# A change to a kernel

A Trainium2 kernel in Tile for eight cores. Each change is traced through the code before it is run; then its result is given, and at the end why.

## The inputs

From the reference program:

~~~python
D_MODEL = 2048
BATCH = 1
SEQ = 256
DEPTH = 1
GRID_W = 64
CTX_LEN = 256
RET_HEADS = 8
RET_DK = 128
RET_DV = 128
RET_CHUNK = 128
RET_W = RET_HEADS * RET_DV
MLA_HEADS = 8
MLA_Q_LORA = 512
MLA_KV_LORA = 256
MLA_NOPE = 128
MLA_ROPE = 64
MLA_DV = 128
MLA_W = MLA_HEADS * MLA_DV
Q_BLOCK = 128
MIX_W = RET_W + MLA_W
IN_SIZES = (RET_HEADS * RET_DK, RET_HEADS * RET_DK, RET_W, RET_W, MLA_Q_LORA, MLA_KV_LORA, MLA_ROPE)
IN_W = sum(IN_SIZES)
N_GROUPS = 4
EXPERTS_PER_GROUP = 8
TOP_K = 2
D_EXPERT = 512
ROPE_BASE = 10000.0
EPS = 1e-6
DEEPNORM_ALPHA = (2.0 * DEPTH) ** 0.25
DEEPNORM_BETA = (8.0 * DEPTH) ** -0.25
F32 = jnp.float32
kernel_name = 'hybrid_retention_mla_hmoe_diffusion_block'
~~~

The reference program's inputs, by name, type and shape, before any split over the cores:

~~~text
x: bfloat16 [1, 256, 2048]
c: bfloat16 [1, 2048]
ctx: bfloat16 [1, 256, 2048]
c_ctx: bfloat16 [2048]
w_ada: bfloat16 [1, 2048, 12288]
b_ada: bfloat16 [1, 12288]
w_in: bfloat16 [1, 2048, 4928]
ret_decay: bfloat16 [1, 2, 8]
ret_gn_w: bfloat16 [1, 1024]
mla_q_norm: bfloat16 [1, 512]
mla_kv_norm: bfloat16 [1, 256]
w_uq: bfloat16 [1, 512, 1536]
w_ukv: bfloat16 [1, 256, 2048]
w_o: bfloat16 [1, 2048, 2048]
ln1_w: bfloat16 [1, 2048]
ln1_b: bfloat16 [1, 2048]
router_group_w: bfloat16 [1, 2048, 4]
router_group_b: bfloat16 [1, 4]
router_expert_w: bfloat16 [1, 4, 2048, 8]
router_expert_b: bfloat16 [1, 4, 8]
expert_w_gate: bfloat16 [1, 4, 8, 2048, 512]
expert_w_up: bfloat16 [1, 4, 8, 2048, 512]
expert_w_down: bfloat16 [1, 4, 8, 512, 2048]
ln2_w: bfloat16 [1, 2048]
ln2_b: bfloat16 [1, 2048]
~~~

## The kernel

This version passes the check below. Parts that the changes do not touch are left out, as marked.

~~~python
import numpy as np
from concourse import mybir
from contextlib import ExitStack
import concourse.bass as bass
from concourse.kernels.custom_comms.mesh import (
    tile_mesh_allgather_device as allgather, tile_mesh_alltoall_device as alltoall)
from concourse.replica_groups import get_cc_xor_peer_info
G = [list(range(8))]
ALL = ("core_a", "core_b", "hbm")
BF, F16, F32 = mybir.dt.bfloat16, mybir.dt.float16, mybir.dt.float32
AF = mybir.ActivationFunctionType
OP = mybir.AluOpType
EPS = 1e-6
ALPHA = 2.0 ** 0.25
D = 2048
C = 64
RING = 20
RING2 = 7
FETCH = (10, 1, 9, 2, 48)
def input_shard_spec():
    ex = (None, ("core_a", "core_b"), "hbm", None, None)
    return {
        "expert_w_gate": ex, "expert_w_up": ex, "expert_w_down": ex,
        "w_uq": (None, None, ALL), "w_ukv": (None, None, ALL),
        "ret_decay": (None, None, ALL), "ret_gn_w": (None, ALL),
    }
def rope_tables():
    pos = np.arange(256)
    rows, cols = pos // 64, pos % 64
    def table(width):
        half = width // 2
        fr = 10000.0 ** (-np.arange(0, half, 2, dtype=np.float32) / half)
        cs, sn = [], []
        for p in (rows, cols):
            a = p[:, None].astype(np.float32) * fr[None].astype(np.float32)
            cs += [np.cos(a)]
            sn += [np.sin(a)]
        return np.concatenate(cs, 1), np.concatenate(sn, 1)
    c1, s1 = table(128)
    c2, s2 = table(64)
    t = np.concatenate([c1, s1, c2, s2], 1).astype(np.float32)
    return np.ascontiguousarray(t.reshape(2, 128, 192).transpose(1, 0, 2))
def kernel(tc, ins, outs):
    nc = tc.nc
    V, A, P, T, S = nc.vector, nc.scalar, nc.gpsimd, nc.tensor, nc.sync
# ... lines 46 to 55 left out
    for th in range(2):
# ... lines 57 to 68 left out
    c_rope = nc.inline_tensor(rope_tables(), name="c_rope")
    with ExitStack() as top:
        sb = top.enter_context(tc.sbuf_pool(name="sb", bufs=1))
        psp = top.enter_context(tc.psum_pool(name="ps", bufs=8))
        top.enter_context(tc.manual_schedule())
        pha, phb, ph2, phr = ExitStack(), ExitStack(), ExitStack(), ExitStack()
        right = bass.opposite_side(nc.default_side)
        pa = pha.enter_context(tc.sbuf_pool(name="pa", bufs=1))
        p1 = phb.enter_context(tc.sbuf_pool(name="p1", bufs=1, side=right))
        def ps(dt=F32):
            return psp.tile([128, 512 if dt == F32 else 1024], dt, name="ps", tag="ps")
        def warm(n):
            for _ in range(n):
                w_ = ps()
                T.matmul(out=w_[:], lhsT=id16, rhs=k16[:, 0:512], start=True, stop=True)
        bulk = []
        small = []
        def load(o, i, ahead=3, after=None):
            ins_ = S.dma_start(out=o, in_=i)
            if len(bulk) >= ahead:
                tc.add_manual_dep(ins_.ins, bulk[-ahead].ins.name, mybir.DependencyInfo(
                    mybir.DependencyClass.Sync, mybir.DependencyReason.DATA), reason="pace")
            if after is not None:
                tc.add_manual_dep(ins_.ins, after.ins.name, mybir.DependencyInfo(
# ... lines 93 to 98 left out
        def load_ada(pool, part, after=None):
            ts = []
            for hf in range(2):
                t = (pool.tile([128, 8, 256], BF, name="ada%d%d" % (part, hf), offset=4096 * (1 + 2 * part + hf)) if pool is pa
                     else wtile([128, 8, 256]))
                src = ins["w_ada"][0, :, bass.ds(pid * 256 + 2048 * part, 256)].rearrange("(p k) c -> p k c", p=128)
                load(t[:], src[:, 8 * hf:8 * hf + 8, :], after=None if hf else after)
                ts.append(t)
            return ts
        xc = pa.tile([64, 2048], BF, name="xc", offset=0)
        cc = sb.tile([128, 2, 16], BF, name="cc")
        k16 = sb.tile([128, 512], F16, name="k16")
        sel = sb.tile([32, 15, 128], F16, name="csel")
        ropec = p1.tile([128, 2, 192], F32, name="ropec")
        brow = sb.tile([6, 256], BF, name="brow")
# ... lines 114 to 122 left out
        wlx = pa.tile([128, 16, 104], BF, name="wlx", offset=45056)
        load(wlx[:], i=ins["w_in"][0, :, bass.ds(pid * 104 + 4096, 104)].rearrange("(k p) c -> p k c", p=128))
        wlc = pa.tile([128, 16, 40], BF, name="wlc", offset=48384)
        load(wlc[:], ins["w_in"][0, :, bass.ds(pid * 40 + 4608, 40)].rearrange("(k p) c -> p k c", p=128))
        wuq = p1.tile([128, 4, 192], BF, name="wuq")
        load(wuq[:], ins["w_uq"][0].rearrange("(p k) c -> p k c", p=128))
        wukv = p1.tile([128, 2, 256], BF, name="wukv")
# ... lines 130 to 133 left out
        mhalf = sb.tile([128, 8], F32, name="mhalf")
        P.memset(mhalf[:], -0.5)
        dec = p1.tile([128, 2], BF, name="dec")
        P.dma_start(out=dec[:], in_=ins["ret_decay"].rearrange("a b c -> a (b c)").broadcast_to([128, 2]))
        nrm = p1.tile([128, 6], BF, name="nrm")
        P.dma_start(out=nrm[:, 0:4], in_=ins["mla_q_norm"][0].rearrange("(p k) -> p k", p=128))
        P.dma_start(out=nrm[:, 4:6], in_=ins["mla_kv_norm"][0].rearrange("(p k) -> p k", p=128))
        P.dma_start(out=sel[:], in_=c_sel[:, :, :])
        P.dma_start(out=ropec[:], in_=c_rope[:, :, :])
        one16 = sb.tile([128, 128], F16, name="one16")
        P.memset(one16[:], 1.0)
        dmat = p1.tile([128, 512], F32, name="dmat")
        P.iota(dmat[:].rearrange("p (a b) -> p a b", a=2), pattern=[[-128, 2], [1, 256]], base=0, channel_multiplier=-1,
               allow_small_or_imprecise_dtypes=True)
        def rstd(o, var_eps, n):
            P.tensor_tensor(out=o, in0=var_eps, in1=mhalf[:o.shape[0], 0:n], op=OP.pow)
        KS = 128.0 ** -0.5
        dd, dm = [], []
        dmm = p1.tile([128, 2, 512], F32, name="dmm", tag="dmm")
        for sgn in (0, 1):
            a_ = p1.tile([128, 512], F32, name="dd%d" % sgn, tag="pe%d" % sgn)
# ... lines 155 to 159 left out
        lg = p1.tile([128, 6], F32, name="lg")
        V.scalar_tensor_tensor(out=lg[:, 0:2], in0=dec[:], scalar=-1.0, in1=dec[:], op0=OP.mult, op1=OP.min)
        A.activation(out=lg[:, 2:4], in_=lg[:, 0:2], func=AF.Exp)
        A.activation(out=lg[:, 2:4], in_=lg[:, 2:4], func=AF.Ln, bias=1.0)
        sc = pa.tile([128, 2, 16], F32, name="sc", offset=26784)
        sth = pa.tile([128, 2, 16], F32, name="sth", offset=26912)
        sh = sb.tile([128, 16, 2, 2], F16, name="sh")
        A.activation(out=sth[:], in_=cc[:], func=AF.Tanh, scale=0.5)
        st6 = pa.tile([64, 4, 6], F32, name="st6", offset=26624)
        for j in range(4):
            V.bn_stats(out=st6[:, j, :], in_=xc[:, 512 * j:512 * j + 512])
        mv = pa.tile([64, 4], F32, name="mv", offset=26752)
        V.bn_aggr(out=mv[:, 0:2], in_=st6[:])
        V.tensor_scalar(out=mv[:, 1:2], in0=mv[:, 1:2], scalar1=EPS, scalar2=None, op0=OP.add)
        rstd(mv[:, 2:3], mv[:, 1:2], 1)
        xn = pa.tile([64, 2048], F16, name="xn", offset=20480)
        xto = pa.tile([128, 16, 64], F16, name="xto", offset=24576)
# ... lines 177 to 188 left out
        xtg = pa.tile([128, 8, 16, 64], F16, name="xtg", offset=28672)
        V.scalar_tensor_tensor(out=sc[:], in0=sth[:], scalar=1.0, in1=cc[:], op0=OP.add, op1=OP.mult)
        V.tensor_scalar(out=sc[:], in0=sc[:], scalar1=0.5, scalar2=None, op0=OP.mult)
        V.tensor_copy(sh[:, :, 0, :].rearrange("p k s -> p s k"), sc[:])
        V.tensor_tensor(out=sh[:, :, 1, :].rearrange("p k s -> p s k"), in0=sc[:],
                        in1=sh[:, :, 0, :].rearrange("p k s -> p s k"), op=OP.subtract)
        V.tensor_scalar(out=lg[:, 0:2], in0=dec[:], scalar1=0.0, scalar2=None, op0=OP.min)
        V.tensor_tensor(out=lg[:, 0:2], in0=lg[:, 0:2], in1=lg[:, 2:4], op=OP.subtract)
        nlg = p1.tile([128, 4], F32, name="nlg")
        V.tensor_scalar(out=nlg[:, 0:1], in0=lg[:, 1:2], scalar1=-1.0, scalar2=None, op0=OP.mult)
        V.tensor_scalar(out=nlg[:, 2:4], in0=lg[:, 0:2], scalar1=256.0, scalar2=None, op0=OP.mult)
        dk = p1.tile([128, 4, 256], F32, name="dk")
# ... lines 201 to 203 left out
        dtmp = p1.tile([128, 512], F32, name="dtmp")
        A.activation(out=dkc, in_=dmat[:], func=AF.Exp, scale=lg[:, 0:1], bias=nlg[:, 2:3])
        A.activation(out=dtmp[:], in_=dmat[:], func=AF.Exp, scale=nlg[:, 0:1], bias=nlg[:, 3:4])
        id32 = sb.tile([128, 128], F32, name="id32")
        blk32 = sb.tile([128, 128], F32, name="blk32")
# ... lines 209 to 211 left out
        for h in range(2):
            T.matmul(out=pb_[:, 6 * h:6 * h + 6], lhsT=brow[:, 128 * h:128 * h + 128], rhs=id16[:6, :6], start=True, stop=True)
        bcol = sb.tile([128, 6, 2], F32, name="bcol")
        V.tensor_copy(bcol[:].rearrange("p j h -> p h j"), pb_[:, 0:12].rearrange("p (h j) -> p h j", h=2))
        def ada_mm(dst, ts, h, n):
            for k in range(16):
                T.matmul(out=dst, lhsT=ts[k // 8][:, k % 8, 128 * h:128 * h + 128],
                         rhs=sh[:, k, :, 0:n], start=k == 0, stop=k == 15)
        mo = pa.tile([128, 2, 2, 2], F32, name="mo", offset=27040)
# ... lines 221 to 230 left out
        modg = pa.tile([128, 8, 2, 2, 2], F32, name="modg", offset=50944)
# ... lines 232 to 242 left out
        xa = sb.tile([128, 512], F32, name="xa")
        A.activation(out=xa[:], in_=px[:], func=AF.Copy, scale=ALPHA)
        win = pa.tile([128, 16, 512], BF, name="win", offset=53248)
        def load_win(hf, after):
            for j, c0 in enumerate((par * 1024 + pair * 256 + 1024, par * 3072 + pair * 256)):
                load(after=after, o=win[:, 8 * hf:8 * hf + 8, 256 * j:256 * j + 256],
                     i=ins["w_in"][0, 1024 * hf:1024 * hf + 1024, bass.ds(c0, 256)].rearrange("(k p) c -> p k c", p=128))
        load_win(0, mo_in)
        xm = pa.tile([128, 16, 2, 256], F16, name="xm", offset=69632)
# ... lines 252 to 261 left out
                    (V if e_ == "V" else P).tensor_scalar(out=o_, in0=i_, scalar1=scl, scalar2=shf, op0=OP.mult, op1=OP.add)
        rope = p1.tile([128, 2, 384], F32, name="rope")
        for th in range(2):
            for half, c0, o0 in ((32, 0, 0), (16, 128, 256)):
                n = 2 * half
                cv = ropec[:, th, c0:c0 + n].rearrange("p (h f) -> p h f", h=2)
                sv = ropec[:, th, c0 + n:c0 + 2 * n].rearrange("p (h f) -> p h f", h=2)
                cd = rope[:, th, o0:o0 + 2 * n].rearrange("p (h a f) -> p h a f", h=2, a=2)
# ... lines 270 to 274 left out
        lat = pa.tile([128, 288], F16, name="lat", offset=49664)
# ... lines 276 to 281 left out
        for th in range(2):
            V.tensor_copy(lat[:, 104 * th:104 * th + 104], pl[th][:, 0:104])
            lat_in = A.copy(out=lat[:, 208 + 40 * th:248 + 40 * th], in_=pl[2 + th][:, 0:40])
        lx = p1.tile([128, 2, 832], F16, name="lx", tag="lx")
        lc = p1.tile([128, 2, 320], F16, name="lc")
        cnk = p1.tile([128, 2048], F16, name="cnk", tag="t8a")
        cn = cnk[:, 0:1024].rearrange("p (a b) -> p a b", a=2)
        kn = cnk[:, 1024:2048].rearrange("p (a b) -> p a b", a=4)
        ckt = p1.tile([128, 2048], F16, name="ckt", tag="t8b")
        cnt = ckt[:, 0:1024].rearrange("p (a b) -> p a b", a=4)
        knt = ckt[:, 1024:2048].rearrange("p (a b) -> p a b", a=2)
        qp = p1.tile([128, 2, 64], F16, name="qp")
        kp = p1.tile([128, 2, 64], F16, name="kp")
# ... lines 295 to 301 left out
        def do_rope(dst, src, th, n, nh, c0, s0):
            w = 4 * nh
            ct = rope[:, th, c0:c0 + w].unsqueeze(1).broadcast_to([128, n, w])
            t1 = p1.tile([128, 256], F32, name="rp1")
            t2 = p1.tile([128, 256], F32, name="rp2")
# ... lines 307 to 315 left out
        nrmf = p1.tile([128, 6], F32, name="nrmf")
        A.copy(out=nrmf[:], in_=nrm[:])
        V.tensor_tensor(out=dkx, in0=dd[0][:], in1=dm[0], op=OP.mult)
        V.tensor_tensor(out=dd[1][:], in0=dd[1][:], in1=dm[1], op=OP.mult)
        V.tensor_tensor(out=dkx, in0=dkx, in1=dd[1][:], op=OP.add)
        V.tensor_tensor(out=dkc, in0=dkc, in1=dtmp[:], op=OP.add)
        V.tensor_scalar(out=dkc, in0=dkc, scalar1=KS, scalar2=None, op0=OP.mult)
        gnw = p1.tile([128, 128], BF, name="gnw")
        lrow = p1.tile([4, 4, 512], BF, name="lrow")
        rb = sb.tile([32, 36], BF, name="rb")
# ... lines 326 to 330 left out
        rwg = sb.tile([128, 4, 4, 4], BF, name="rwg")
        rwe = sb.tile([128, 4, 4, 4, 8], BF, name="rwe")
# ... lines 333 to 338 left out
        def main_x(hf, th):
            for k in range(8 * hf, 8 * hf + 8):
                T.matmul(out=qkvg[th][:], lhsT=xm[:, k, 0, 128 * th:128 * th + 128], rhs=win[:, k, :],
                         start=k == 0, stop=k == 15)
        def main_c(hf, th):
            for k in range(8 * hf, 8 * hf + 8):
                T.matmul(out=kvc[th][:, 0:256], lhsT=xm[:, k, 1, 128 * th:128 * th + 128],
                         rhs=win[:, k, 0:256], start=k == 0, stop=k == 15)
        for th in range(2):
            main_x(0, th)
        for th in range(2):
            main_c(0, th)
        for th in range(2):
            main_x(1, th)
        def do_rope(dst, src, ct, st, n, w):
            t1 = p1.tile([128, 256], F32, name="rp1")
            t2 = p1.tile([128, 256], F32, name="rp2")
            t1v = t1[:, 0:n * w].rearrange("p (n w) -> p n w", n=n)
            t2v = t2[:, 0:n * w].rearrange("p (n w) -> p n w", n=n)
            V.tensor_tensor(out=t1v, in0=src, in1=ct, op=OP.mult)
            f = w // 4
            for a in range(2):
                v = [x.rearrange("p n (h a f) -> p n h a f", h=2, a=2) for x in (t2v, src, st)]
                for i in range(n) if n * 2 > 4 else [slice(0, n)]:
                    V.tensor_tensor(out=v[0][:, i, :, a, :], in0=v[1][:, i, :, 1 - a, :], in1=v[2][:, i, :, a, :], op=OP.mult)
            V.tensor_tensor(out=dst, in0=t1v, in1=t2v, op=OP.add)
        ss = p1.tile([128, 6], F32, name="ss")
        junk = p1.tile([128, 512], F32, name="junk", tag="pe1")
        junk2 = p1.tile([128, 512], F32, name="junk2", tag="pe0")
# ... lines 368 to 375 left out
        V.tensor_scalar(out=ss[:, 0:2], in0=ss[:, 0:2], scalar1=1.0 / 512, scalar2=EPS, op0=OP.mult, op1=OP.add)
        rs = p1.tile([128, 6], F32, name="rs")
        rstd(rs[:, 0:2], ss[:, 0:2], 2)
        do_rope(kp[:], lx[:, :, 768:832], rope[:, :, 256:320], rope[:, :, 320:384], 2, 64)
        V.tensor_scalar(out=ss[:, 2:6], in0=ss[:, 2:6], scalar1=1.0 / 256, scalar2=EPS, op0=OP.mult, op1=OP.add)
# ... lines 381 to 387 left out
        pha.close()
        ring = phr.enter_context(tc.sbuf_pool(name="ring", bufs=1, reuse_waits="tile"))
        slot = [0]
        order = list(range(RING)) + list(range(8)) + [RING + i for i in range(RING2)]
        order += list(range(8, RING)) + (list(range(RING + RING2)) * 8)
        def wtile(shape):
            o = order[slot[0]]
            pool, o = (ring, o) if o < RING else (rings[0], o - RING)
            t = pool.tile(shape, BF, name="ew%d" % slot[0], offset=4096 * o)
            slot[0] += 1
            return t
        rings = []
        ada25 = [load_ada(ring, j, lat_in if j == 2 else None) for j in (2, 3, 4)]
        wo = p1.tile([128, 2, 2048], BF, name="wo")
# ... lines 402 to 430 left out
        def fetch(n, after=None):
            i = len(bulk)
            for _, _ in zip(range(n), stream):
                pass
            if after is not None:
                tc.add_manual_dep(bulk[i].ins, after.ins.name, mybir.DependencyInfo(
                    mybir.DependencyClass.Sync, mybir.DependencyReason.DATA), reason="behind the exchange")
        fetch(FETCH[0])
        def mod_cols(j, ts):
            p_ = ps()
            for h in range(2):
                ada_mm(p_[:, 2 * h:2 * h + 2].unsqueeze(2), ts, h, 1)
            c_ = sb.tile([128, 2], F32, name="mc%d" % j)
            pv_ = p_[:, 0:4].rearrange("p (h l) -> p h l", h=2)
            V.tensor_tensor(out=c_[:], in0=pv_[:, :, 0], in1=bcol[:, j], op=OP.add)
            if j == 4:
                V.scalar_tensor_tensor(out=c_[:], in0=c_[:], scalar=1.0, in1=pv_[:, :, 1], op0=OP.add, op1=OP.add)
            else:
                V.tensor_tensor(out=c_[:], in0=c_[:], in1=pv_[:, :, 1], op=OP.add)
            return c_
        mrg = p1.tile([8, 4, 256], F32, name="mrg")
        def mod_rows(cols, name):
            n = len(cols)
            mrow = p1.tile([1, 1024], F32, name=name, tag="t8a")
            for i2 in range(0, n, 2):
                p_ = ps()
                for i in range(i2, min(n, i2 + 2)):
                    for h in range(2):
                        o0 = 256 * (i - i2) + 128 * h
                        T.transpose(out=p_[0:1, o0:o0 + 128], in_=cols[i][:, h:h + 1], identity=id32[:])
                w_ = 256 * min(2, n - i2)
                A.copy(out=mrow[:, 256 * i2:256 * i2 + w_], in_=p_[0:1, 0:w_])
            return mrow
        def spread(row, name):
            hl = p1.tile([8, 2, 256], F16, name="hl" + name)
            P.tensor_copy(hl[:, 0], row)
            P.tensor_tensor(out=hl[:, 1], in0=row, in1=hl[:, 0], op=OP.subtract)
            p_ = ps()
            for b in range(2):
                for l in range(2):
                    T.matmul(out=p_[:, 256 * b:256 * b + 256], lhsT=sel[0:8, 5 + b], rhs=hl[:, l], start=l == 0, stop=l == 1)
            t = sb.tile([128, 512], F32, name=name)
            A.copy(out=t[:], in_=p_[:])
            return t[:]
        def spread_ln(i):
            pw_ = ps()
            T.matmul(out=pw_[:], lhsT=sel[0:4, 4], rhs=lrow[:, i], start=True, stop=True)
            t = sb.tile([128, 512], BF, name="lnw%d" % i)
            A.copy(out=t[:], in_=pw_[:])
            lnw.append(t)
# ... lines 481 to 501 left out
        ev = p1.tile([128, 2, 2, 3, 128], F16, name="ev", tag="dmm")
        ex = p1.tile([128, 2, 2, 3, 128], F16, name="ex")
        for th in range(2):
            main_c(1, th)
        for th in range(2):
# ... lines 507 to 510 left out
        xch = ExitStack()
        cc_ = xch.enter_context(tc.collective(replica_groups=G, shared_outs=[ex[:]], sems=1, stream="pr",
                                              alternate_barrier_sems=True))
        for arm in tc.SwitchCoreId([mybir.EngineType.Pool], n=128):
            peer = get_cc_xor_peer_info(arm.logical, 1, node_id_4=arm.node_id_4)
# ... lines 516 to 522 left out
        kpt = p1.tile([64, 512], F16, name="kpt")
        for th in range(2):
# ... lines 525 to 528 left out
        for th in range(2):
# ... lines 530 to 533 left out
        qn = p1.tile([128, 256], F16, name="qn")
# ... lines 535 to 538 left out
        kno = p1.tile([128, 512], F16, name="kno")
# ... lines 540 to 544 left out
        qpt = p1.tile([64, 256], F16, name="qpt")
        for th in range(2):
            T.transpose(out=ppe[:64, 128 * th:128 * th + 128], in_=qp[:, th], identity=id16)
        V.tensor_copy(qpt[:], ppe[:64, 0:256])
        qk = p1.tile([128, 2, 2, 128], F16, name="qk")
        sg = p1.tile([128, 2, 128], F32, name="sg")
        tg = p1.tile([128, 2, 128], F32, name="tg")
        def rope_main(th):
            A.activation(out=tg[:, th], in_=ex[:, 1, th, 1], func=AF.Tanh, scale=0.5)
            do_rope(qk[:, th], ex[:, 0, th, 0:2],
                    rope[:, th, 0:128].unsqueeze(1).broadcast_to([128, 2, 128]),
                    rope[:, th, 128:256].unsqueeze(1).broadcast_to([128, 2, 128]), 2, 128)
        pp = p1.tile([128, 2, 512], F16, name="pp")
        SCL = 192.0 ** -0.5
        psc = [ps(), ps()]
        mxs, pes = [], []
        def scores(th):
            T.matmul(out=psc[th][:], lhsT=qn[:, 128 * th:128 * th + 128], rhs=kno[:], start=True, stop=False)
            T.matmul(out=psc[th][:], lhsT=qpt[:, 128 * th:128 * th + 128], rhs=kpt[:], start=False, stop=True)
            mx = p1.tile([128, 8], F32, name="mx", tag="mx%d" % th)
            V.tensor_reduce(out=mx[:, 0:1], in_=psc[th][:], axis=mybir.AxisListType.X, op=OP.max)
            V.tensor_scalar(out=mx[:, 1:2], in0=mx[:, 0:1], scalar1=-SCL, scalar2=None, op0=OP.mult)
            pe_ = p1.tile([128, 512], F32, name="pe_", tag="pe%d" % th)
            A.activation(out=pe_[:], in_=psc[th][:], func=AF.Exp, scale=SCL, bias=mx[:, 1:2], accum_out=mx[:, 2:3])
            mxs.append(mx)
            pes.append(pe_)
# ... lines 571 to 577 left out
        for th in range(2):
# ... lines 579 to 581 left out
        for th in range(2):
            T.transpose(out=pq[:, 128 * th:128 * th + 128], in_=qk[:, th, 1, :], identity=id16)
            T.transpose(out=pq[:, 512 + 128 * th:640 + 128 * th], in_=qk[:, th, 0, :], identity=id16)
        for th in range(2):
            T.transpose(out=pq[:, 256 + 128 * th:384 + 128 * th], in_=ex[:, 0, th, 2], identity=id16)
        qkt = p1.tile([128, 768], F16, name="qkt")
        A.copy(out=qkt[:], in_=pq[:, 0:768])
        vm = p1.tile([128, 4, 128], F16, name="vm")
# ... lines 590 to 596 left out
        pt_s = p1.tile([128, 4, 256], F16, name="pt_s")
        for th in range(2):
# ... lines 599 to 601 left out
        at = p1.tile([128, 4, 256], F16, name="at")
        for j2 in range(2):
            pa_ = ps()
            for j in range(2):
                T.matmul(out=pa_[:, 256 * j:256 * j + 256], lhsT=qkt[:, 256 + 128 * (2 * j2 + j):384 + 128 * (2 * j2 + j)],
                         rhs=qkt[:, 0:256], start=True, stop=True)
            V.tensor_tensor(out=at[:, 2 * j2:2 * j2 + 2].rearrange("p a b -> p (a b)"), in0=pa_[:],
                            in1=dk[:, 2 * j2:2 * j2 + 2].rearrange("p a b -> p (a b)"), op=OP.mult)
        A.copy(out=pt_s[:].rearrange("p a b -> p (a b)"), in_=ppt[:])
        for th in range(2):
# ... lines 612 to 614 left out
        for th in range(2):
# ... lines 616 to 618 left out
        mixT = p1.tile([128, 2, 256], F16, name="mixT")
# ... lines 620 to 623 left out
        ret = p1.tile([128, 2, 128], F16, name="ret")
        m2 = p1.tile([128, 2, 4], F32, name="m2")
        on = p1.tile([128, 2, 128], F32, name="on")
        for th in range(2):
            s6 = p1.tile([128, 6], F32, name="s6", tag="s6%d" % th)
            V.bn_stats(out=s6[:], in_=po[:, 128 * th:128 * th + 128])
            V.bn_aggr(out=m2[:, th, 0:2], in_=s6[:])
        V.tensor_scalar(out=m2[:, :, 2], in0=m2[:, :, 1], scalar1=EPS, scalar2=None, op0=OP.add)
        rstd(m2[:, :, 3], m2[:, :, 2], 2)
        for th in range(2):
            V.scalar_tensor_tensor(out=on[:, th], in0=po[:, 128 * th:128 * th + 128], scalar=m2[:, th, 0:1], in1=sg[:, th],
                                   op0=OP.subtract, op1=OP.mult)
        for th in range(2):
# ... lines 637 to 639 left out
        for th in range(2):
# ... lines 641 to 643 left out
        part = p1.tile([128, 4, 2, 512], F16, name="part")
        recv = p1.tile([128, 4, 2, 512], F16, name="recv", tag="t8b")
        g2b = sb.tile([128, 4, 512], F16, name="g2b")
        g2h = sb.tile([8, 256], F16, name="g2h")
        def spread_gate2(q):
            pg2 = ps()
            for b in range(2):
                T.matmul(out=pg2[:, 256 * b:256 * b + 256], lhsT=sel[0:8, 7 + 2 * q + b], rhs=g2h[:], start=True, stop=True)
            A.copy(out=g2b[:, q], in_=pg2[:])
        with tc.collective(replica_groups=G, shared_outs=[mrg[:], recv[:]], sems=5, stream="wo") as cc_:
            i1 = cc_.remote_dma_broadcast_einops(mrg[:].rearrange("r j c -> r (j c)"), mrow[:],
                                                 remote_sem=cc_.sems[0], repeat="R p f -> S (R p) f")
            i2 = []
            for n in range(4):
# ... lines 658 to 668 left out
                if n == 0:
                    fetch(FETCH[1], pin)
            cc_.wait_inc(cc_.sems[0], i1, acquire=[mrg[:]])
            gate1 = spread(mrg[:, 0], "gate1")
            spread_ln(0)
            for i in range(1, 4):
                spread_ln(i)
            shift2, scale2 = spread(mrg[:, 1], "shift2"), spread(mrg[:, 2], "scale2")
            P.tensor_copy(g2h[:], mrg[:, 3])
            mix = ps()
            for n in range(4):
                cc_.wait_inc(cc_.sems[1 + n], i2[n], acquire=[recv[:, n]])
                for th in range(2):
                    T.matmul(out=mix[32 * n:32 * n + 32, :], lhsT=sumk[:, 32 * th:32 * th + 32], rhs=recv[:, n, th],
                             start=th == 0, stop=th == 1, skip_group_check=True, tile_position=(0, 32 * n))
        phb.close()
        p2 = ph2.enter_context(tc.sbuf_pool(name="p2", bufs=1, side=right, reuse_waits="tile"))
        rings.append(ph2.enter_context(tc.sbuf_pool(name="ring2", bufs=1, side=right, reuse_waits="tile")))
        fetch(FETCH[2], pin)
        rwf = p2.tile([128, 4, 4, 36], F32, name="rwf")
# ... lines 689 to 691 left out
        ida = p2.tile([128, 128], F32, name="ida")
        V.tensor_scalar(out=ida[:], in0=id32[:], scalar1=ALPHA, scalar2=None, op0=OP.mult)
        epsc = p2.tile([128, 1], F32, name="epsc")
        P.memset(epsc[:], EPS)
        def norm_stats(u, pieces=1, before=None):
            s6 = p2.tile([128, 2, 6], F32, name="ls6", tag="ls6")
            m = p2.tile([128, 8], F32, name="lm", tag="lm")
# ... lines 699 to 705 left out
            pb = ps()
            T.matmul(out=pb[:, 0:2], lhsT=blk32[:], rhs=m[:, 0:2], start=True, stop=True)
            V.scalar_tensor_tensor(out=m[:, 5:6], in0=pb[:, 0:1], scalar=pb[:, 0:1], in1=epsc[:], op0=OP.mult, op1=OP.subtract)
            V.tensor_scalar(out=m[:, 2:3], in0=pb[:, 1:2], scalar1=m[:, 5:6], scalar2=None, op0=OP.subtract)
# ... lines 710 to 712 left out
        def spread_all_gate2():
            for q in range(4):
                spread_gate2(q)
        def affine_norm(dst, u, w, b, between=None):
            mu, rs_ = norm_stats(u)
            if between:
                between()
            tmp = p2.tile([128, 512], F32, name="tmp", tag="tmp")
            V.scalar_tensor_tensor(out=tmp[:], in0=u, scalar=mu, in1=w, op0=OP.subtract, op1=OP.mult)
            V.scalar_tensor_tensor(out=dst, in0=tmp[:], scalar=rs_, in1=b, op0=OP.mult, op1=OP.add)
        u = p2.tile([128, 512], F32, name="u")
        h = p2.tile([128, 512], F32, name="h")
        V.tensor_tensor(out=u[:], in0=mix[:], in1=gate1, op=OP.mult)
        V.tensor_tensor(out=u[:], in0=u[:], in1=xa[:], op=OP.add)
        affine_norm(h[:], u[:], lnw[0][:], lnw[1][:], spread_all_gate2)
        t32 = p2.tile([128, 512], F32, name="t32")
        t16 = p2.tile([128, 512], F16, name="t16")
        affine_norm(t32[:], h[:], scale2, shift2)
        warm(4)
        t16i = V.tensor_copy(t16[:], t32[:])
        fetch(FETCH[3], t16i)
        tg_ = p2.tile([128, 4, 2, 512], F16, name="tgath", tag="q8a")
# ... lines 735 to 737 left out
        for j in range(4):
            T.transpose(out=ptt[:, 128 * j:128 * j + 128], in_=t32[:].rearrange("p (f j) -> p j f", j=4)[:, j], identity=id32[:])
        warm(1)
        ttT = p2.tile([128, 4, 128], F32, name="ttT")
        A.copy(out=ttT[:].rearrange("p j q -> p (j q)"), in_=ptt[:])
        plg = ps()
        for q in range(4):
            for j in range(4):
                T.matmul(out=plg[:32, 0:36], lhsT=ttT[:, j, 32 * q:32 * q + 32],
                         rhs=rwf[:, q, j, :], start=q == 0 and j == 0, stop=q == 3 and j == 3)
        warm(18)
        lgt = p2.tile([32, 36], F32, name="lgt")
        V.tensor_tensor(out=lgt[:], in0=plg[:32, 0:36], in1=rb[:], op=OP.add)
        rt = p2.tile([32, 16], F32, name="rt")
        oh = p2.tile([32, 2, 4], F32, name="oh")
        em = p2.tile([32, 4, 8], F32, name="em")
        ex = p2.tile([32, 32], F32, name="ex")
        s2 = p2.tile([32, 32], F32, name="s2")
        gt = p2.tile([32, 32], F32, name="gt")
        emf = em[:].rearrange("p g e -> p (g e)")
        X = mybir.AxisListType.X
        V.tensor_reduce(out=rt[:, 0:1], in_=lgt[:, 0:4], axis=X, op=OP.max, negate=True)
        V.tensor_scalar(out=oh[:, 0], in0=lgt[:, 0:4], scalar1=rt[:, 0:1], scalar2=0.0, op0=OP.add, op1=OP.is_equal)
        A.activation(out=rt[:, 4:8], in_=lgt[:, 0:4], func=AF.Exp, bias=rt[:, 0:1], accum_out=rt[:, 1:2])
        V.tensor_scalar(out=oh[:, 1], in0=oh[:, 0], scalar1=-1.0, scalar2=1e30, op0=OP.add, op1=OP.mult)
        V.tensor_tensor(out=em[:], in0=lgt[:, 4:36].rearrange("p (g e) -> p g e", g=4),
                        in1=oh[:, 0].unsqueeze(2).broadcast_to([32, 4, 8]), op=OP.mult)
        V.tensor_tensor(out=em[:], in0=em[:], in1=oh[:, 1].unsqueeze(2).broadcast_to([32, 4, 8]), op=OP.add)
        V.max(out=rt[:, 8:16], in_=emf)
        V.tensor_scalar(out=ex[:], in0=emf, scalar1=rt[:, 8:9], scalar2=None, op0=OP.subtract)
        A.activation(out=ex[:], in_=ex[:], func=AF.Exp)
        V.tensor_scalar(out=s2[:], in0=emf, scalar1=rt[:, 9:10], scalar2=None, op0=OP.is_ge)
        V.scalar_tensor_tensor(out=s2[:], in0=ex[:], scalar=1.0, in1=s2[:], op0=OP.mult, op1=OP.mult, accum_out=rt[:, 2:3])
        V.tensor_tensor(out=rt[:, 2:3], in0=rt[:, 2:3], in1=rt[:, 1:2], op=OP.mult)
        V.reciprocal(out=rt[:, 3:4], in_=rt[:, 2:3])
        gti = V.tensor_scalar(out=gt[:], in0=s2[:], scalar1=rt[:, 3:4], scalar2=None, op0=OP.mult)
        fetch(FETCH[4], gti)
        gx = p2.tile([128, 2, 4], F32, name="gx")
        alltoall(tc, gx[:], gt[:], "R (th tl) (S e) -> S (R tl) th e", sizes={"th": 2, "e": 4}, replica_groups=G, stream="gx")
        mk = p2.tile([128, 8], F16, name="mk")
        gxv = gx[:].rearrange("p a b -> p (a b)")
        V.tensor_scalar(out=mk[:], in0=gxv, scalar1=0.0, scalar2=None, op0=OP.is_gt)
        ppos = ps()
        T.matmul(out=ppos[:, 0:8], lhsT=tri16, rhs=mk[:], start=True, stop=False, skip_group_check=True)
        T.matmul(out=ppos[:, 4:8], lhsT=one16[:], rhs=mk[:, 0:4], start=False, stop=True, skip_group_check=True)
        pos = p2.tile([128, 8], F32, name="pos")
        for th in range(2):
            T.matmul(out=ppos[:, 8:12], lhsT=one16[:], rhs=mk[:, 4 * th:4 * th + 4], start=th == 0, stop=th == 1,
                     skip_group_check=True)
        V.tensor_scalar(out=pos[:], in0=mk[:], scalar1=-1024.0, scalar2=1024.0, op0=OP.mult, op1=OP.add)
        V.tensor_tensor(out=pos[:], in0=pos[:], in1=ppos[:, 0:8], op=OP.add)
        selt = p2.tile([128, 8, 64], F16, name="sel")
        selg = p2.tile([128, 8, 64], F16, name="selg")
        V.tensor_tensor(out=selt[:], in0=iota16.unsqueeze(1).broadcast_to([128, 8, 64]),
                        in1=pos[:].unsqueeze(2).broadcast_to([128, 8, 64]), op=OP.is_equal)
        V.tensor_tensor(out=selg[:], in0=selt[:], in1=gxv.unsqueeze(2).broadcast_to([128, 8, 64]), op=OP.mult)
        over = p2.tile([1, 1], mybir.dt.int32, name="over")
        V.tensor_reduce(out=over[:], in_=ppos[0:1, 8:12], axis=X, op=OP.max)
        tsel = p2.tile([128, 16, 256], F16, name="tsel", tag="q8b")
        tgv = tg_[:]
        def gather(k2):
            pg = ps()
            for k in range(2):
                for th in range(2):
                    T.matmul(out=pg[:, 256 * k:256 * k + 256], lhsT=tgv[:, k2 // 2, th, 128 * ((2 * k2 + k) % 4):128 * ((2 * k2 + k) % 4) + 128],
                             rhs=selt[:, 4 * th:4 * th + 4].rearrange("p a b -> p (a b)"), start=th == 0, stop=th == 1)
            o_ = tsel[:, 2 * k2:2 * k2 + 2].rearrange("p a b -> p (a b)")
            if k2 % 2:
                A.copy(out=o_, in_=pg[:])
            else:
                V.tensor_copy(o_, pg[:])
        sgt = p2.tile([128, 2, 2, 128], F16, name="sgt")
        def gates_out():
            psg = ps(F16)
            for pr_ in range(2):
                for th in range(2):
                    T.transpose(out=psg[:, 256 * pr_ + 128 * th:256 * pr_ + 128 * th + 128],
                                in_=selg[:, 4 * th + 2 * pr_:4 * th + 2 * pr_ + 2].rearrange("p a b -> p (a b)"), identity=id16)
            V.tensor_copy(sgt[:].rearrange("p a b c -> p (a b c)"), psg[:, 0:512])
        ysel = p2.tile([128, 2048], F16, name="ysel", tag="ysel")
        ypart = p2.tile([128, 2, 4, 512], F16, name="ypart", tag="q8d")
        recv2 = p2.tile([128, 4, 2, 512], F16, name="recv2", tag="q8b")
        ypre = p2.tile([128, 4, 2, 512], F16, name="ypre")
        def down(pr_, n, c0=0, w=512):
            py = ps()
            for ft in range(4):
                for i in range(2):
                    e = 2 * pr_ + i
                    rhs = (chunks[e, 2, n][:, ft, c0:c0 + w] if pr_ else chunks[e, 2, ft][:, 512 * n:512 * n + 512])
                    T.matmul(out=py[64 * i:64 * i + 64, 0:w], lhsT=hids[pr_][:, ft, 64 * i:64 * i + 64], rhs=rhs,
                             start=ft == 0, stop=ft == 3, skip_group_check=True)
            V.tensor_tensor(out=ysel[:, 512 * n + c0:512 * n + c0 + w], in0=py[:, 0:w], in1=g2b[:, n, c0:c0 + w], op=OP.mult)
        hids = {}
        banks, ths = {}, {}
        def grow(pr_, gu, ks):
            if (pr_, gu) not in banks:
                banks[pr_, gu] = ps()
            for k in ks:
                for i in range(2):
                    e = 2 * pr_ + i
                    T.matmul(out=banks[pr_, gu][64 * i:64 * i + 64, :], lhsT=tsel[:, k, 64 * e:64 * e + 64],
                             rhs=chunks[e, gu, k // 4][:, k % 4, :], start=k == 0, stop=k == 15, skip_group_check=True)
        def silu(pr_):
            th_ = p2.tile([128, 512], F32, name="th_", tag="th_")
            A.activation(out=th_[:], in_=banks[pr_, 0][:], func=AF.Tanh, scale=0.5)
            V.scalar_tensor_tensor(out=th_[:], in0=th_[:], scalar=1.0, in1=banks[pr_, 0][:], op0=OP.add, op1=OP.mult)
            ths[pr_] = th_
        def hidden(pr_, between=None):
            hid = p2.tile([128, 512], F16, name="hid", tag="hid")
            V.scalar_tensor_tensor(out=hid[:], in0=ths[pr_][:], scalar=0.5, in1=banks[pr_, 1][:], op0=OP.mult, op1=OP.mult)
            if between:
                between()
            ph_ = ps(F16)
            for ft in range(4):
                T.transpose(out=ph_[:, 128 * ft:128 * ft + 128], in_=hid[:, 128 * ft:128 * ft + 128], identity=id16)
            hidT = p2.tile([128, 4, 128], F16, name="hidT", tag="hidT%d" % pr_)
            V.tensor_copy(hidT[:].rearrange("p a b -> p (a b)"), ph_[:, 0:512])
            hids[pr_] = hidT
        gather(0)
        gather(1)
        for k2 in range(8):
            if k2 < 6:
                gather(k2 + 2)
            grow(0, 0, (2 * k2, 2 * k2 + 1))
        silu(0)
        grow(0, 1, range(16))
        gates_out()
        hidden(0, lambda: grow(1, 0, range(8)))
        for n in range(4):
            down(0, n)
        for n in range(4):
            for th in range(2):
                py = ps()
                T.matmul(out=py[:], lhsT=sgt[:, 0, th], rhs=ysel[:, 512 * n:512 * n + 512], start=True, stop=True)
                if th:
                    V.tensor_copy(ypre[:, n, th], py[:])
                else:
                    A.copy(out=ypre[:, n, th], in_=py[:])
                grow(1, 0, (8 + 2 * n + th,))
        silu(1)
        ET = mybir.EngineType
        flag = nc.values_load(over[:], engines=[ET.PE, ET.DVE, ET.Activation, ET.Pool], min_val=0, max_val=256,
                              skip_runtime_bounds_check_because="a count of tokens is at most 256")
        with tc.If(flag > C):
            wx = [p2.tile([128, 2, 2048], BF, name="wx")]
            fx = p2.tile([128, 4096], F16, name="fx", tag="q8d")
            hx = p2.tile([128, 4, 192], F16, name="hx", tag="ttT")
            sgx = p2.tile([128, 2, 2, 128], F16, name="sgx", tag="t32")
            yx = p2.tile([128, 2, 512], F16, name="yx", tag="u")
            thx = p2.tile([128, 384], F32, name="thx", tag="tmp")
# ... lines 888 to 892 left out
            V.tensor_scalar(out=pos[:], in0=pos[:], scalar1=-float(C), scalar2=None, op0=OP.add)
            nx = [0]
            def fetchx(shape, src):
                w = wx[0][:, nx[0] % 2].rearrange("p (a b) -> p a b", a=shape[0])
                nx[0] += 1
                P.dma_start(out=w, in_=src)
                return w
            for e in range(4):
# ... lines 901 to 930 left out
                for n in range(4):
                    w = fetchx([4, 512], ins["expert_w_down"][0, 0, e, :, 512 * n:512 * n + 512].rearrange(
                        "(k p) f -> p k f", p=128))
                    for g, m in ((0, 128), (1, 64)):
                        py = ps()
                        for ft in range(4):
                            T.matmul(out=py[0:m, :], lhsT=hx[:, ft, 128 * g:128 * g + m], rhs=w[:, ft], start=ft == 0, stop=ft == 3)
                        V.tensor_tensor(out=yx[0:m, g], in0=py[0:m, :], in1=g2b[0:m, n], op=OP.mult)
                    for th in range(2):
                        py = ps()
                        for g, m in ((0, 128), (1, 64)):
                            T.matmul(out=py[:], lhsT=sgx[0:m, g, th], rhs=yx[0:m, g], start=g == 0, stop=g == 1)
                        V.tensor_tensor(out=ypre[:, n, th], in0=py[:], in1=ypre[:, n, th], op=OP.add)
        acc = ps()
        def start_acc():
            T.matmul(out=acc[:], lhsT=ida[:], rhs=h[:], start=True, stop=False, skip_group_check=True)
        grow(1, 1, range(12))
        start_acc()
        grow(1, 1, range(12, 16))
        hidden(1)
        pieces = ((0, 0, 512), (1, 0, 512), (2, 0, 512), (3, 0, 256), (3, 256, 256))
        ob = p2.tile([128, 512], BF, name="ob")
        og = p2.tile([128, 4, 2, 512], BF, name="og", tag="q8a")
        ogv = og[:].rearrange("p q h c -> p (q h) c")
        with tc.collective(replica_groups=G, shared_outs=[recv2[:]], sems=5, stream="y") as cc_:
            incs = []
            def spread_tokens(i):
                n, c0, w = pieces[i]
                ys = []
                for th in range(2):
                    py = ps()
                    T.matmul(out=py[:, 0:w], lhsT=sgt[:, 1, th], rhs=ysel[:, 512 * n + c0:512 * n + c0 + w],
                             start=True, stop=True)
                    if th or i < 3:
                        yt = p2.tile([128, 512], F16, name="yt", tag="yt%d" % th)
                        A.copy(out=yt[:, 0:w], in_=py[:, 0:w])
                        py = yt
                    ys.append(py)
                return ys
            def send(i, ys):
                n, c0, w = pieces[i]
                cs = slice(c0, c0 + w)
                for th in range(2):
                    V.tensor_tensor(out=ypart[:, th, n, cs], in0=ys[th][:, 0:w], in1=ypre[:, n, th, cs], op=OP.add)
                incs.append(cc_.remote_dma_broadcast_einops(recv2[:, n, :, cs], ypart[:, :, n, cs], remote_sem=cc_.sems[i],
                                                            rearrange="R (S tl) th c -> S (R tl) th c", sizes={"tl": 16}))
            def ysum(i):
                n, c0, w = pieces[i]
                cs = slice(c0, c0 + w)
                cc_.wait_inc(cc_.sems[i], incs[i], acquire=[recv2[:, n, :, cs]])
                for th in range(2):
                    T.matmul(out=acc[32 * n:32 * n + 32, cs], lhsT=sumk[:, 32 * th:32 * th + 32],
                             rhs=recv2[:, n, th, cs], start=False, stop=th == 1, skip_group_check=True,
                             tile_position=(0, 32 * n))
            down(1, *pieces[0])
# ... lines 986 to 991 left out
            for i in range(3):
                ysum(i)
            mu, rs_ = norm_stats(acc[:], 2, lambda i: ysum(3 + i))
        tmp = p2.tile([128, 512], F32, name="tmp", tag="tmp")
        with tc.collective(replica_groups=G, shared_outs=[og[:]], sems=2, stream="og") as cc_:
            incs = []
            for hf in range(2):
                cs = slice(256 * hf, 256 * hf + 256)
                V.scalar_tensor_tensor(out=tmp[:, cs], in0=acc[:, cs], scalar=mu, in1=lnw[2][:, cs], op0=OP.subtract, op1=OP.mult)
            for hf in range(2):
                cs = slice(256 * hf, 256 * hf + 256)
# ... lines 1003 to 1015 left out
~~~

## The check

Each version is built for the chip and then run in the instruction-level simulator with its race detector on. The run must end, and the outputs must be finite and agree with the reference within bounds. A version can fail by a data race, a semaphore race, a deadlock, NaN or inf, wrong values, a read of memory that it has not written, or a refusal by the build. The simulator fills memory that was never written with NaN and refuses most reads of bytes that still belong to an earlier tile. Tile gives a tile its slot at its first write; tiles of one tag take their slots in the order in which the code first writes them, while other ready work may be reordered; a deadlock over slots is found when the kernel is built.

## Change 1, to the kernel above

~~~diff
--- before.py
+++ after.py
@@ -15,7 +15,7 @@
 D = 2048
 C = 64
 RING = 20
-RING2 = 7
+RING2 = 9
 FETCH = (10, 1, 9, 2, 48)
 def input_shard_spec():
     ex = (None, ("core_a", "core_b"), "hbm", None, None)
@@ -69,7 +69,7 @@
     c_rope = nc.inline_tensor(rope_tables(), name="c_rope")
     with ExitStack() as top:
         sb = top.enter_context(tc.sbuf_pool(name="sb", bufs=1))
-        psp = top.enter_context(tc.psum_pool(name="ps", bufs=8))
+        psp = top.enter_context(tc.psum_pool(name="ps", bufs=7))
         top.enter_context(tc.manual_schedule())
         pha, phb, ph2, phr = ExitStack(), ExitStack(), ExitStack(), ExitStack()
         right = bass.opposite_side(nc.default_side)
@@ -673,14 +673,14 @@
             spread_ln(0)
             for i in range(1, 4):
                 spread_ln(i)
-            shift2, scale2 = spread(mrg[:, 1], "shift2"), spread(mrg[:, 2], "scale2")
-            P.tensor_copy(g2h[:], mrg[:, 3])
             mix = ps()
             for n in range(4):
                 cc_.wait_inc(cc_.sems[1 + n], i2[n], acquire=[recv[:, n]])
                 for th in range(2):
                     T.matmul(out=mix[32 * n:32 * n + 32, :], lhsT=sumk[:, 32 * th:32 * th + 32], rhs=recv[:, n, th],
                              start=th == 0, stop=th == 1, skip_group_check=True, tile_position=(0, 32 * n))
+            shift2, scale2 = spread(mrg[:, 1], "shift2"), spread(mrg[:, 2], "scale2")
+            P.tensor_copy(g2h[:], mrg[:, 3])
         phb.close()
         p2 = ph2.enter_context(tc.sbuf_pool(name="p2", bufs=1, side=right, reuse_waits="tile"))
         rings.append(ph2.enter_context(tc.sbuf_pool(name="ring2", bufs=1, side=right, reuse_waits="tile")))
@@ -745,7 +745,9 @@
             for j in range(4):
                 T.matmul(out=plg[:32, 0:36], lhsT=ttT[:, j, 32 * q:32 * q + 32],
                          rhs=rwf[:, q, j, :], start=q == 0 and j == 0, stop=q == 3 and j == 3)
-        warm(18)
+        acc = psp.tile([128, 512], F32, name="acc", tag="acc", bufs=1)
+        T.matmul(out=acc[:], lhsT=ida[:], rhs=h[:], start=True, stop=False, skip_group_check=True)
+        warm(12)
         lgt = p2.tile([32, 36], F32, name="lgt")
         V.tensor_tensor(out=lgt[:], in0=plg[:32, 0:36], in1=rb[:], op=OP.add)
         rt = p2.tile([32, 16], F32, name="rt")
@@ -853,18 +855,17 @@
             hidT = p2.tile([128, 4, 128], F16, name="hidT", tag="hidT%d" % pr_)
             V.tensor_copy(hidT[:].rearrange("p a b -> p (a b)"), ph_[:, 0:512])
             hids[pr_] = hidT
-        gather(0)
-        gather(1)
         for k2 in range(8):
-            if k2 < 6:
-                gather(k2 + 2)
-            grow(0, 0, (2 * k2, 2 * k2 + 1))
+            gather(k2)
+        grow(0, 0, range(16))
         silu(0)
         grow(0, 1, range(16))
         gates_out()
         hidden(0, lambda: grow(1, 0, range(8)))
         for n in range(4):
             down(0, n)
+        grow(1, 0, range(8, 16))
+        silu(1)
         for n in range(4):
             for th in range(2):
                 py = ps()
@@ -873,13 +874,11 @@
                     V.tensor_copy(ypre[:, n, th], py[:])
                 else:
                     A.copy(out=ypre[:, n, th], in_=py[:])
-                grow(1, 0, (8 + 2 * n + th,))
-        silu(1)
         ET = mybir.EngineType
         flag = nc.values_load(over[:], engines=[ET.PE, ET.DVE, ET.Activation, ET.Pool], min_val=0, max_val=256,
                               skip_runtime_bounds_check_because="a count of tokens is at most 256")
         with tc.If(flag > C):
-            wx = [p2.tile([128, 2, 2048], BF, name="wx")]
+            wx = [p2.tile([128, 2048], BF, name="wx"), p2.tile([128, 2048], BF, name="wx1", tag="ysel")]
             fx = p2.tile([128, 4096], F16, name="fx", tag="q8d")
             hx = p2.tile([128, 4, 192], F16, name="hx", tag="ttT")
             sgx = p2.tile([128, 2, 2, 128], F16, name="sgx", tag="t32")
@@ -893,7 +892,7 @@
             V.tensor_scalar(out=pos[:], in0=pos[:], scalar1=-float(C), scalar2=None, op0=OP.add)
             nx = [0]
             def fetchx(shape, src):
-                w = wx[0][:, nx[0] % 2].rearrange("p (a b) -> p a b", a=shape[0])
+                w = wx[nx[0] % 2][:].rearrange("p (a b) -> p a b", a=shape[0])
                 nx[0] += 1
                 P.dma_start(out=w, in_=src)
                 return w
@@ -941,12 +940,7 @@
                         for g, m in ((0, 128), (1, 64)):
                             T.matmul(out=py[:], lhsT=sgx[0:m, g, th], rhs=yx[0:m, g], start=g == 0, stop=g == 1)
                         V.tensor_tensor(out=ypre[:, n, th], in0=py[:], in1=ypre[:, n, th], op=OP.add)
-        acc = ps()
-        def start_acc():
-            T.matmul(out=acc[:], lhsT=ida[:], rhs=h[:], start=True, stop=False, skip_group_check=True)
-        grow(1, 1, range(12))
-        start_acc()
-        grow(1, 1, range(12, 16))
+        grow(1, 1, range(16))
         hidden(1)
         pieces = ((0, 0, 512), (1, 0, 512), (2, 0, 512), (3, 0, 256), (3, 256, 256))
         ob = p2.tile([128, 512], BF, name="ob")
~~~

### Trace

1. Hunks in order.
   - `RING2` 7→9: `order` and the pool `ring2`, 4096-byte slots on the right side.
   - PSUM pool `ps`: default bufs 8→7.
   - `shift2`, `scale2` and the `g2h` copy move behind the `mix` matmuls.
   - `acc` becomes its own tag `acc` with bufs=1 and is started before the router logic; `warm(18)`→`warm(12)`.
   - All eight `gather` calls precede one `grow(0, 0, range(16))`. `grow(1, 0, range(8, 16))` and `silu(1)` move ahead of the `ypre` loop.
   - `wx` [128,2,2048] becomes two [128,2048] tiles, the second named `wx1` under tag `ysel`. `fetchx` selects by `nx[0] % 2`.
   - The late `acc = ps()` and `start_acc` go; `grow(1, 1, range(16))` runs in one piece.

2. `RING2`. `order` is 0..19, then 0..7, then entries 20..28, then 8..19, then full laps of 29. Positions 0–27 lie in `ring`, 28–36 in `ring2`, 37–48 in `ring` again, and 49 onward restart at slot 0. The four `load_ada` calls on the ring take 8 tiles. If each `fetch` item is one tile, FETCH[0]=10 brings 18 and FETCH[1]=1 brings 19, and `rings[0]` is appended before FETCH[2]. Is `rings[0]` read while empty? Position 28 is not reached by 19 tiles. Twelve chunks for each of four experts make 48, so the last position is about 55, which is ring slot 6; its previous holder is position 26, an early tile. No inverted reuse shows. The stream generator is left out, so the exact content of each position is not visible.

3. Space. `ring2` grows 7×4096 = 28672 to 9×4096 = 36864, so +8192 bytes per partition. The untagged `wx` was 2×2048×2 = 8192 and is now 4096. `wx1` is 2048×2 = 4096 bytes, equal to `ysel` [128,2048] F16, so its tag does not grow. The net is +4096. Several `p2` tiles may be in omitted lines and the total cannot be formed, so nothing is concluded.

4. PSUM capacity. Seven `ps` banks plus one `acc` bank make 8 banks of 2 KiB, the size of PSUM per the Trainium skill's PSUM page. Does any stretch need eight `ps` tiles at once? At `scores`, `psc` holds two; `ppe` and others are partly left out. In the expert part, `banks[0,0]`, `banks[0,1]`, `banks[1,0]`, `ph_` and one or two `py` are open, at most six. At the end, `banks[1,1]`, `ph_` and `py` pairs are open with `acc` apart. The printed stretches fit; the left-out ones decide the attention phase and are not guessed at.

5. The moved spreads. `mix` is now first written before `spread(mrg[:, 1])`. Each spread takes one rotating bank and `A.copy` empties it. `mix` is read later by `V.tensor_tensor(out=u[:], in0=mix[:], in1=gate1`. Two more `ps` tiles plus `mix` stay within seven. The wait `cc_.wait_inc(cc_.sems[0], i1, acquire=[mrg[:]])` still precedes all reads of `mrg`, and `phb.close()` still follows them. `g2h` is in `sb` and is written before `spread_all_gate2` reads it. This closes.

6. Early `acc`. The matmul reads `ida`, written by `V.tensor_scalar(out=ida[:]`, and `h`, written by the first `affine_norm`. Both are fp32 in SBUF, legal matmul operands as before. Could another start flag clear its bits before `ysum` adds with `start=False`? The PSUM page says a first matmul clears only its own bank in the quadrants it writes. Tag `acc` owns its bank from that matmul to the last read, and no other tile carries the tag. The `ysum` writes add onto set bits. `h` is not rewritten. This closes. The shorter `warm` only removes dummy matmuls.

7. Gathers. `gather(k2)` writes `tsel[:, 2*k2:2*k2+2]`: trip 0 writes 0,1; trip 4 writes 8,9; trip 7 writes 14,15. `grow(0, 0, range(16))` then reads all 16. Each `pg` bank is emptied by A or V, so eight gathers through seven banks rotate. `grow(1, 0)` gets k 0..7 inside `hidden(0, ...)` and 8..15 afterwards, once each, with start only at k=0 and stop at 15. `silu(1)` follows k=15. Tag `th_`: the second `th_` waits for `hidden(0)`, which has already read `ths[0]`. `hidden(1)` reads `ths[1]` later. This closes.

8. `wx1` and tag `ysel`. Pool `p2` has `bufs=1`, so `ysel` and `wx1` share one slot.
   - First write of `ysel`: `down(0, 0)`, through `V.tensor_tensor(out=ysel[:, 512 * n + c0:...`, before the If. Trips n=0..3 fill all 2048 columns.
   - Reads before the If: `rhs=ysel[:, 512 * n:512 * n + 512]` in the `ypre` loop, ending with n=3, th=1.
   - In the If: with nx=0 `fetchx` writes `wx[0]`; with nx=1 it writes `wx[1]`, which is `wx1`. The printed `w_down` loop alone calls it four times per expert, so `wx1` is certainly written in the traced code, whatever the omitted lines hold.
   - After the If: `down(1, *pieces[0])` writes `ysel[:, 0:512]` through the same closure, and `spread_tokens` reads `ysel`. No new `ysel` tile is created in a printed line after the If.

9. Is the old `ysel` free when `wx1` needs its slot? The contents are dead at that moment, but the tile object is not. A tile's release depends on all its accessors, and `down(1, ...)` and `spread_tokens` are accessors placed behind the If. So the first DMA into `wx1` needs a release that stands behind the writes of `down(1, ...)`. Those writes stand behind the If, which is one discrete unit and contains the DMA. The schedule is also manual, so `down(1, ...)` cannot be taken ahead.

10. Could the other shared tags in the If refute this? `fx` uses `q8d`, shared with `ypart`, whose `tile()` call is earlier. But `ypart` is first written in `send`, after the If, so slot order is `fx` then `ypart`. `thx` on `tmp`, `hx` on `ttT`, `sgx` on `t32` and `yx` on `u` follow tiles whose printed last uses lie before the If. `recv2` on `q8b` is first written after `grow(1, 1)` has read `tsel`. None has a predecessor with accesses on both sides of the If. `ysel` does: written before it and used again after it. The cycle stands.

11. Does it depend on `flag > C` at run time? No: slots are assigned when the kernel is built, and the body of the If is scheduled whether or not it is later taken. Small overflow counts do not avoid it.

12. Last hunk. `grow(1, 1, range(16))` covers k 0..15 once; `acc` was started in step 6. Nothing further arises.

13. Weighing. The slot cycle on tag `ysel` is certain on every schedule and would be met at build time. Space (+4 KiB net) and seven `ps` banks in the unseen attention lines remain merely possible. The forecast is a deadlock: `wx1` waits for the release of `ysel`, whose last accesses wait behind the If that writes `wx1`.

Verdict before the run: it deadlocks (chance of passing: 4 in 100).

### Result

The version deadlocked.

~~~text
concourse.bass_interp.DeadlockException: Deadlock detected!
Tile wx1_1706 (needed by I-1704, BassTileConditionalBlock from kernel.py::880) is waiting for a slot of tag 'ysel' of pool 'p2' (bufs=1); all of that tag's slots are held by ysel_1462.
If the tiles on a line above must be live at the same time, raise bufs= for their tag or give some of them another tag.
Core 0, ins I-2946, InstMatmult from kernel.py::840 deadlocked waiting for instruction I-1704, BassTileConditionalBlock from kernel.py::880 to start in instruction I-2946
Core 0, ins I-2946, InstMatmult from kernel.py::840 deadlocked waiting for instruction I-2942, InstMatmult from kernel.py::941 to start in instruction I-2946
Core 0, ins I-2947, InstMatmult from kernel.py::840 deadlocked waiting for instruction I-2942, InstMatmult from kernel.py::941 to start in instruction I-2947
Core 0, ins I-2947, InstMatmult from kernel.py::840 deadlocked waiting for instruction I-2946, InstMatmult from kernel.py::840 to start in instruction I-2947
Core 0, ins I-2948, InstMatmult from kernel.py::840 deadlocked waiting for instruction I-2947, InstMatmult from kernel.py::840 to start in instruction I-2948
Core 0, ins I-2949, InstMatmult from kernel.py::840 deadlocked waiting for instruction I-2942, InstMatmult from /op
~~~

## Trying a fix

Steps 8 to 10 found this: wx1_1706, needed by conditional block I-1704 (line 880), awaits ysel_1462, the only slot of tag 'ysel' in p2. Down and spread_tokens after the If need a fresh ysel tile, so the old one ends before it. The message is cut.

~~~diff
--- before.py
+++ after.py
@@ -941,4 +941,5 @@
                             T.matmul(out=py[:], lhsT=sgx[0:m, g, th], rhs=yx[0:m, g], start=g == 0, stop=g == 1)
                         V.tensor_tensor(out=ypre[:, n, th], in0=py[:], in1=ypre[:, n, th], op=OP.add)
+        ysel = p2.tile([128, 2048], F16, name="ysel2", tag="ysel")
         grow(1, 1, range(16))
         hidden(1)
~~~

First writes on the tag now run ysel, wx1, ysel2. The last printed read of the old tile is in the ypre loop before the If. Both closures look up ysel when called, and down(1) fills each piece before spread_tokens reads it. No bytes are added, since all three need 4096. The risk is the seven rotating PSUM banks in left-out lines, which the deadlock may have hidden. Chance of passing: 81 in 100.

The patched version passed the check.

The pass confirms that a fresh tile behind the If removes the cycle, and that the space and the seven rotating banks hold in the check; the patched version was not run on a chip. The patch cures the fault, adds no order beyond the slot's own and gives up nothing of the change. That `down(1, ...)` fills each piece before `spread_tokens` reads it rests partly on left-out lines. No other printed place needs mending.

## Why change 1 failed

A tile's release depends on all its accessors, those reached through closures called later included, so dead contents do not free a slot. An If is scheduled as one unit, and a tile that it needs cannot wait for an access that is held behind it, as the manual schedule holds `down(1, ...)` here. Before the change `wx` had its own tag, so no tile inside the If needed the slot of `ysel`.

On a chip. The build stops while the instructions are being ordered, so no program exists and nothing reaches a chip.

The trace in hindsight. The forecast was right, and by the real cause. Steps 8 and 9 decided it.

Step 10 is false at "None has a predecessor with accesses on both sides". `tsel`, the predecessor of `recv2` on `q8b`, has them: `gather` writes it before the If and `grow(1, 1, range(16))` reads it after. It is harmless because `recv2` is first written after the If.

Step 2 rested on the unprinted stream, and step 4 left the attention phase open. The patched version keeps `RING2 = 9`, the same tile sizes and seven banks, and passed, so the space and bank doubts of steps 3 and 4 are settled for the check.

To carry over. When a tile first written inside an If borrows a tag whose slots are all held by earlier tiles, list every access of those tiles, those made through closures called after the If included. Where the schedule holds later work behind the If, as the manual one does here, one of them must have its last access before the If. If the old contents are dead there, a new tile for the later uses gives that; otherwise the borrower needs another tag or the tag another slot.
